# Final combine of the expert outputs: gather split in two phases, new landing buffers, and reordered add and norm steps

A Trainium2 kernel in raw Bass, reviewed for correctness before it was run.

## The reference

~~~python
import jax, jax.numpy as jnp
from jax import lax
import numpy as np
D_MODEL = 1024
BATCH = 1
SEQ = 512
DEPTH = 1
CHUNK = 64
A_HEADS = 8
A_HEAD_DIM = 64
A_WIDTH = A_HEADS * A_HEAD_DIM
A_LEFT_CHUNKS = 8
A_BAND = (A_LEFT_CHUNKS + 1) * CHUNK
REL_CLIP = 128
B_BLOCK = 128
B_GROUPS = 4
B_WIDTH = D_MODEL // 2
B_GROUP_DIM = B_WIDTH // B_GROUPS
C_WIDTH = D_MODEL // 2
C_BLOCKS = 8
C_BLOCK_DIM = C_WIDTH // C_BLOCKS
CONV_WIDTH = 4
LRU_C = 8.0
N_BRANCH = 3
IN_COLS = 3 * A_WIDTH + 2 * B_WIDTH + 2 * C_WIDTH + N_BRANCH * D_MODEL
N_GROUPS = 4
EXPERTS_PER_GROUP = 4
N_EXPERTS = N_GROUPS * EXPERTS_PER_GROUP
TOP_K = 2
D_EXPERT = D_MODEL // 2
EPS = 1e-6
kernel_name = 'hybrid_streaming_gated_trunk'
def rms_norm(x, g):
    x32 = x.astype(jnp.float32)
    y = x32 * lax.rsqrt(jnp.mean(x32 * x32, axis=-1, keepdims=True) + EPS)
    return (y * g.astype(jnp.float32)).astype(x.dtype)
def chunked_rel_attention(q, k, v, rel_bias):
    b, s, _ = q.shape
    nc = s // CHUNK
    shp = (b, nc, CHUNK, A_HEADS, A_HEAD_DIM)
    q = q.reshape(shp)
    pad = ((0, 0), (A_LEFT_CHUNKS, 0), (0, 0), (0, 0), (0, 0))
    kp = jnp.pad(k.reshape(shp), pad)
    vp = jnp.pad(v.reshape(shp), pad)
    k_band = jnp.concatenate([kp[:, j:j + nc] for j in range(A_LEFT_CHUNKS + 1)], axis=2)
    v_band = jnp.concatenate([vp[:, j:j + nc] for j in range(A_LEFT_CHUNKS + 1)], axis=2)
    scores = jnp.einsum('bcqhd,bckhd->bhcqk', q, k_band).astype(jnp.float32) * (A_HEAD_DIM ** -0.5)
    q_pos = A_LEFT_CHUNKS * CHUNK + jnp.arange(CHUNK)
    k_pos = jnp.arange(A_BAND)
    rel = jnp.clip(q_pos[:, None] - k_pos[None, :], -REL_CLIP, REL_CLIP) + REL_CLIP
    bias = rel_bias.astype(jnp.float32)[:, rel]
    key_chunk = jnp.arange(nc)[:, None] - A_LEFT_CHUNKS + k_pos[None, :] // CHUNK
    valid = key_chunk >= 0
    scores = jnp.where(valid[None, None, :, None, :], scores + bias[None, :, None], -1e30)
    probs = jax.nn.softmax(scores, axis=-1).astype(v.dtype)
    out = jnp.einsum('bhcqk,bckhd->bcqhd', probs, v_band)
    return out.reshape(b, s, A_WIDTH)
def chunked_spatial_gating(u, v, norm_g, w_s, b_s):
    b, s, _ = u.shape
    nb = s // B_BLOCK
    u = jax.nn.gelu(u)
    v = rms_norm(jax.nn.gelu(v), norm_g).reshape(b, nb, B_BLOCK, B_GROUPS, B_GROUP_DIM)
    causal = jnp.tril(jnp.ones((B_BLOCK, B_BLOCK), dtype=bool))
    w = jnp.where(causal[None], w_s, jnp.zeros_like(w_s))
    mixed = jnp.einsum('gts,bnsgc->bntgc', w, v) + b_s.T[None, None, :, :, None]
    return u * mixed.reshape(b, s, B_WIDTH)
def causal_depthwise_conv(x, w, bias):
    s = x.shape[1]
    xp = jnp.pad(x, ((0, 0), (CONV_WIDTH - 1, 0), (0, 0)))
    return sum(xp[:, j:j + s] * w[j] for j in range(CONV_WIDTH)) + bias
def block_diag_linear(x, w, bias):
    b, s, _ = x.shape
    y = jnp.einsum('bshi,hij->bshj', x.reshape(b, s, C_BLOCKS, C_BLOCK_DIM), w)
    return y.reshape(b, s, C_WIDTH) + bias
def _lin_rec_combine(left, right):
    a1, b1 = left
    a2, b2 = right
    return a1 * a2, a2 * b1 + b2
def rg_lru(x, w_a, b_a, w_x, b_x, lam):
    r = jax.nn.sigmoid(block_diag_linear(x, w_a, b_a)).astype(jnp.float32)
    i = jax.nn.sigmoid(block_diag_linear(x, w_x, b_x))
    log_a = -LRU_C * r * jax.nn.softplus(-lam.astype(jnp.float32))
    a = jnp.exp(log_a)
    mult = jnp.sqrt(jnp.maximum(-jnp.expm1(2.0 * log_a), 0.0))
    bterm = mult * (i * x).astype(jnp.float32)
    _, h = lax.associative_scan(_lin_rec_combine, (a, bterm), axis=1)
    return h.astype(x.dtype)
def hybrid_mixer(xn, w_in, b_gate, rel_bias, sgu_norm_g, sgu_w, sgu_b, conv_w, conv_b,
                 rg_wa, rg_ba, rg_wx, rg_bx, rg_lambda, w_branch, w_out):
    b, s, _ = xn.shape
    proj = xn @ w_in
    cuts = [A_WIDTH, 2 * A_WIDTH, 3 * A_WIDTH,
            3 * A_WIDTH + B_WIDTH, 3 * A_WIDTH + 2 * B_WIDTH,
            3 * A_WIDTH + 2 * B_WIDTH + C_WIDTH, 3 * A_WIDTH + 2 * B_WIDTH + 2 * C_WIDTH]
    q, k, v, u, sv, xg, xr, gl = jnp.split(proj, cuts, axis=-1)
    a_out = chunked_rel_attention(q, k, v, rel_bias)
    b_out = chunked_spatial_gating(u, sv, sgu_norm_g, sgu_w, sgu_b)
    c_out = jax.nn.gelu(xg) * rg_lru(causal_depthwise_conv(xr, conv_w, conv_b),
                                     rg_wa, rg_ba, rg_wx, rg_bx, rg_lambda)
    gates = jax.nn.sigmoid(gl.reshape(b, s, N_BRANCH, D_MODEL) + b_gate)
    merged = (gates[:, :, 0] * (a_out @ w_branch[0])
              + gates[:, :, 1] * (b_out @ w_branch[1])
              + gates[:, :, 2] * (c_out @ w_branch[2]))
    return merged @ w_out
def hierarchical_moe(x, wg, bg, we, be, w_gate, w_up, w_down):
    b, s, d = x.shape
    xt = x.reshape(b * s, d)
    g_logits = (xt @ wg + bg).astype(jnp.float32)
    g_probs = jax.nn.softmax(g_logits, axis=-1)
    g_idx = jnp.argmax(g_logits, axis=-1)
    g_w = jnp.take_along_axis(g_probs, g_idx[:, None], axis=-1)
    e_logits = (xt @ we + be).astype(jnp.float32).reshape(-1, N_GROUPS, EXPERTS_PER_GROUP)
    e_logits = jnp.take_along_axis(e_logits, g_idx[:, None, None], axis=1)[:, 0]
    e_probs = jax.nn.softmax(e_logits, axis=-1)
    top_p, top_i = lax.top_k(e_probs, TOP_K)
    top_p = top_p / jnp.sum(top_p, axis=-1, keepdims=True)
    expert_id = g_idx[:, None] * EXPERTS_PER_GROUP + top_i
    combine = jnp.sum(jax.nn.one_hot(expert_id, N_EXPERTS, dtype=jnp.float32)
                      * (g_w * top_p)[..., None], axis=1).astype(x.dtype)
    y = jnp.zeros_like(xt)
    for e in range(N_EXPERTS):
        h = jax.nn.silu(xt @ w_gate[e]) * (xt @ w_up[e])
        y = y + combine[:, e:e + 1] * (h @ w_down[e])
    return y.reshape(b, s, d)
def setup_inputs(seed: int = 0) -> dict:
    key = jax.random.key(seed)
    ks = jax.random.split(key, 26)
    f32 = jnp.float32
    L = DEPTH
    def nrm(k, shape, scale):
        return jax.random.normal(k, shape, f32) * scale
    u_lam = jax.random.uniform(ks[14], (L, C_WIDTH), f32, 0.9, 0.999)
    a0 = u_lam ** (1.0 / LRU_C)
    rg_lambda = jnp.log(a0) - jnp.log1p(-a0)
    return {
        'x': nrm(ks[0], (BATCH, SEQ, D_MODEL), 1.0),
        'norm1_g': 1.0 + nrm(ks[1], (L, D_MODEL), 0.02),
        'w_in': nrm(ks[2], (L, D_MODEL, IN_COLS), D_MODEL ** -0.5),
        'b_gate': nrm(ks[3], (L, N_BRANCH, D_MODEL), 0.02),
        'rel_bias': nrm(ks[4], (L, A_HEADS, 2 * REL_CLIP + 1), 0.1),
        'sgu_norm_g': 1.0 + nrm(ks[5], (L, B_WIDTH), 0.02),
        'sgu_w': nrm(ks[6], (L, B_GROUPS, B_BLOCK, B_BLOCK), 0.5 * B_BLOCK ** -0.5),
        'sgu_b': 1.0 + nrm(ks[7], (L, B_GROUPS, B_BLOCK), 0.02),
        'conv_w': nrm(ks[8], (L, CONV_WIDTH, C_WIDTH), CONV_WIDTH ** -0.5),
        'conv_b': nrm(ks[9], (L, C_WIDTH), 0.02),
        'rg_wa': nrm(ks[10], (L, C_BLOCKS, C_BLOCK_DIM, C_BLOCK_DIM), C_BLOCK_DIM ** -0.5),
        'rg_ba': nrm(ks[11], (L, C_WIDTH), 0.02),
        'rg_wx': nrm(ks[12], (L, C_BLOCKS, C_BLOCK_DIM, C_BLOCK_DIM), C_BLOCK_DIM ** -0.5),
        'rg_bx': nrm(ks[13], (L, C_WIDTH), 0.02),
        'rg_lambda': rg_lambda,
        'w_branch': nrm(ks[15], (L, N_BRANCH, A_WIDTH, D_MODEL), A_WIDTH ** -0.5),
        'w_out': nrm(ks[16], (L, D_MODEL, D_MODEL), D_MODEL ** -0.5),
        'norm2_g': 1.0 + nrm(ks[17], (L, D_MODEL), 0.02),
        'router_grp_w': nrm(ks[18], (L, D_MODEL, N_GROUPS), D_MODEL ** -0.5),
        'router_grp_b': nrm(ks[19], (L, N_GROUPS), 0.01),
        'router_exp_w': nrm(ks[20], (L, D_MODEL, N_EXPERTS), D_MODEL ** -0.5),
        'router_exp_b': nrm(ks[21], (L, N_EXPERTS), 0.01),
        'exp_w_gate': nrm(ks[22], (L, N_EXPERTS, D_MODEL, D_EXPERT), D_MODEL ** -0.5),
        'exp_w_up': nrm(ks[23], (L, N_EXPERTS, D_MODEL, D_EXPERT), D_MODEL ** -0.5),
        'exp_w_down': nrm(ks[24], (L, N_EXPERTS, D_EXPERT, D_MODEL), D_EXPERT ** -0.5),
        'final_norm_g': 1.0 + nrm(ks[25], (D_MODEL,), 0.02),
    }
def reference(x, norm1_g, w_in, b_gate, rel_bias, sgu_norm_g, sgu_w, sgu_b, conv_w, conv_b,
              rg_wa, rg_ba, rg_wx, rg_bx, rg_lambda, w_branch, w_out, norm2_g,
              router_grp_w, router_grp_b, router_exp_w, router_exp_b,
              exp_w_gate, exp_w_up, exp_w_down, final_norm_g):
    for l in range(DEPTH):
        xn = rms_norm(x, norm1_g[l])
        x = x + hybrid_mixer(xn, w_in[l], b_gate[l], rel_bias[l], sgu_norm_g[l], sgu_w[l], sgu_b[l],
                             conv_w[l], conv_b[l], rg_wa[l], rg_ba[l], rg_wx[l], rg_bx[l],
                             rg_lambda[l], w_branch[l], w_out[l])
        xn = rms_norm(x, norm2_g[l])
        x = x + hierarchical_moe(xn, router_grp_w[l], router_grp_b[l], router_exp_w[l], router_exp_b[l],
                                 exp_w_gate[l], exp_w_up[l], exp_w_down[l])
    return rms_norm(x, final_norm_g)
_drawn_inputs = setup_inputs
def setup_inputs(seed=0):
    import zlib
    import numpy as np
    out = dict(_drawn_inputs(seed))
    spreads = {}
    factors = {'norm1_g': 2.689,
     'b_gate': 8.0,
     'rel_bias': 7.631,
     'sgu_norm_g': 51.718,
     'sgu_b': 20.055,
     'rg_ba': 48.481,
     'rg_bx': 41.308,
     'router_grp_b': 28.368,
     'router_exp_b': 44.904,
     'final_norm_g': 7.862,
     'conv_b': 4.464,
     'norm2_g': 8.0}
    for name, (base, spread) in spreads.items():
        noise = np.random.default_rng([zlib.crc32(name.encode()), seed]).standard_normal(out[name].shape)
        drawn = base * np.exp(spread * noise) if base else spread * noise
        out[name] = __import__('jax').numpy.asarray(drawn.astype(out[name].dtype))
    for name, factor in factors.items():
        out[name] = (out[name] * factor).astype(out[name].dtype)
    return out
~~~

## The kernel before

This version passed the check below.

Parts that the change does not touch are left out, as marked.

~~~python
from collections import namedtuple
from contextlib import ExitStack
import concourse.bass as bass
from concourse import mybir
F32 = mybir.dt.float32
F32R = mybir.dt.float32r
BF16 = mybir.dt.bfloat16
I32 = mybir.dt.int32
ALU = mybir.AluOpType
ACT = mybir.ActivationFunctionType
AX = mybir.AxisListType
P = 128
TOK = 512
NT = TOK // P
D = 1024
KD = D // P
AW = 512
HEADS = 8
DH = AW // HEADS
CHUNK = 64
NPAIR = AW // P
CLIP = 128
LRU_C = 8.0
CONV = 4
NG = 4
EPG = 4
NE = NG * EPG
DE = D // 2
EPS = 1e-6
NEG = -1e30
Q0, K0, V0, U0, SV0, XG0, XR0, GL0 = (AW * i for i in range(8))
HI_SLOTS = 4
RAW_MIX = 4
AHEAD = 3
PER_PAIR = 5
PER_OUT = 9
B_SV = 0
B_V = 4
B_PAIR = 8
B_GATE = B_PAIR + PER_PAIR * NPAIR
B_OUT = B_GATE + PER_OUT * NPAIR
B_EXP = B_OUT + 8
PER_TILE = 12
PAIRED = 14
XR, KK, QQ, UU, XG = range(PER_PAIR)
BRANCH_ORDER = (2, 1, 0)
PAR_LAM, PAR_CB, PAR_BA, PAR_BX, PAR_CW, PAR_GATE = (NPAIR * n for n in (0, 1, 2, 3, 4, 8))
N_PAR = PAR_GATE + 3 * KD
OVER = 7
MAX_TILES = NE + OVER
SLOT_TILES = MAX_TILES + 1
# ... lines 52 to 56 left out
def build(nc, a, out):
    slots = nc.dram_tensor("slots", [SLOT_TILES * P, D], F32, kind="Internal").ap()
    toep = nc.dram_tensor("toep", [HEADS, P, 3 * P], F32, kind="Internal").ap()
# ... lines 60 to 62 left out
    w_g, w_u, w_d = a["exp_w_gate"][0], a["exp_w_up"][0], a["exp_w_down"][0]
    ctx = ExitStack()
    with ctx:
        def sem(name):
            return ctx.enter_context(nc.semaphore(name))
        def psum(name, shape, dt=F32):
            return ctx.enter_context(nc.psum_tensor(name, shape, dt))
        def sb(stack, name, shape, dt=F32):
            return stack.enter_context(nc.sbuf_tensor(name, shape, dt))
        raw = sb(ctx, "raw", [P, 6, 1024])
        w_hi = sb(ctx, "w_hi", [P, HI_SLOTS, 1024], F32R)
        w_lo = sb(ctx, "w_lo", [P, HI_SLOTS, 1024], F32R)
# ... lines 75 to 77 left out
        minus_half = sb(ctx, "minus_half", [P, 1])
        w_first = sb(ctx, "w_first", [P, 2, NT])
        slot_idx = sb(ctx, "slot_idx", [P, 2 * NT], I32)
        par = sb(ctx, "par", [P, N_PAR])
        chan = sb(ctx, "chan", [P, 8, NPAIR])
        att = sb(ctx, "att", [P, 2, 4])
        macc = sb(ctx, "macc", [P, 2, TOK])
        AREA_A, AREA_B = 30 * 256, 34 * 256
        with ExitStack() as s0:
            sb(s0, "pad_a0", [P, AREA_A + AREA_B])
            x0 = sb(s0, "x0", [P, NT, D])
            x0_sq = sb(s0, "x0_sq", [P, D])
            g1_rows = sb(s0, "g1_rows", [P, D])
        with ExitStack() as s1:
            v_rows = sb(s1, "v_rows", [P, NT, AW])
            bias = sb(s1, "bias", [P, HEADS, 2 * P])
# ... lines 94 to 109 left out
            gu = sb(s1, "gu", [P, TOK])
            sb(s1, "pad_b1", [P, AREA_B - (NT * AW + 4 * P + 4 * P + AW + 2 * NPAIR * P + CONV - 1 + 7 * TOK)])
            br_hi = sb(s1, "br_hi", [P, 3, NPAIR, TOK], F32R)
            br_lo = sb(s1, "br_lo", [P, 3, NPAIR, TOK], F32R)
            xn_hi = sb(s1, "xn_hi", [P, KD, TOK], F32R)
            xn_lo = sb(s1, "xn_lo", [P, KD, TOK], F32R)
        with ExitStack() as s2:
            x_rows = sb(s2, "x_rows", [P, NT, D])
            raw_a = sb(s2, "raw_a", [P, 3, 1024])
            sb(s2, "pad_a2", [P, AREA_A - NT * D - 3 * 1024])
            mg_hi = sb(s2, "mg_hi", [P, KD, TOK], F32R)
            mg_lo = sb(s2, "mg_lo", [P, KD, TOK], F32R)
            sb(s2, "pad_b2", [P, AREA_B - 2 * KD * TOK])
            xn2 = sb(s2, "xn2", [P, NT, D])
            g2_rows = sb(s2, "g2_rows", [P, D])
            gf_rows = sb(s2, "gf_rows", [P, D])
            xn2T = sb(s2, "xn2T", [P, 2, D])
            route = sb(s2, "route", [P, 26, NT * NE])
            tri = sb(s2, "tri", [P, 2, P], BF16)
            picked_bf = sb(s2, "picked_bf", [P, NT, NE], BF16)
            router_w = sb(s2, "router_w", [P, KD, NG + NE])
            router_b = sb(s2, "router_b", [P, NG + NE])
            xT_hi = sb(s2, "xT_hi", [P, KD, P], F32R)
            xT_lo = sb(s2, "xT_lo", [P, KD, P], F32R)
            hT_hi = sb(s2, "hT_hi", [P, DE // P, P], F32R)
            hT_lo = sb(s2, "hT_lo", [P, DE // P, P], F32R)
            silu = sb(s2, "silu", [P, DE])
            hid = sb(s2, "hid", [P, DE])
            y_tile = sb(s2, "y_tile", [P, D])
            raw_c = sb(s2, "raw_c", [P, 4, 1024])
        with ExitStack() as s3:
            sb(s3, "pad_a3", [P, AREA_A + AREA_B])
            sb(s3, "pad_x3", [P, NT * D])
            sb(s3, "pad_g3", [P, 2 * D])
            y_got = sb(s3, "y_got", [P, 4, D])
        with ExitStack() as s5:
            sb(s5, "pad_a5", [P, AREA_A])
            raw_mg = sb(s5, "raw_mg", [P, 8, 1024])
        with ExitStack() as s4:
            sb(s4, "pad_a4", [P, NT * D])
            y_more = sb(s4, "y_more", [P, 4, D])
        gate_buf = raw[:, 4:6, :].rearrange("p a (b n) -> p (a b) n", n=TOK)
        def turned_x(t):
            return ps[:, 2 * t:2 * t + 2, :].rearrange("p a (b n) -> p (a b) n", n=P)
        def macc_of(k):
            return gate_buf[:, 3, :] if k % 2 == 0 else macc[:, 0, :]
        def y_lo(t):
            return y_got[:, t, :]
        def y_hi(t):
            return y_more[:, t, :]
        ps = psum("ps", [P, 8, 512])
        S = {n: sem(n) for n in (
            "x0_sq_done x0_stat x0_rstd x0_norm x0_turned xn_hi_done xn_done "
            "hi_act lo_pool lo_dve w_used taken "
            "ident_done consts_pool consts_dve zero_done zeros_stored "
            "g1_in chan_in diag_in sgu_in relb_in toep_rev toep_out bias_in bias_done route_in g2_in "
            "sgu_raw sguT_ps sguT_done mask_done sv_sq sv_stat sv_rstd sv_done sp_exp sp_done conv_done gates_ps gates_done "
            "decay_done mult_in mult_done aux_taken c_mid b_mid ch bh c_ready b_ready mix_ps "
            "scores_ps biased exped inv_done normed probsT_ps probsT_done out_ps a_hi a_ready "
            "gate_ready wb_taken macc_done mg_hi_done mg_done x_again x2_ps x2_done x2_sq x2_stat x2_rstd xn2_done "
            "xn2T_ps xn2T_done logits_ps gexp_in gexp_done eexp_done picked counts_ps routed scattered tab "
            "x_even_in x_odd_in xT_ps xT_hi_done xT_done silu_done hid_done hT_ps hT_hi_done hT_done y_act y_dve y_even_stored y_odd_stored y_last_stored all_stored "
            "y_got_in y_sum y_sq y_stat y_rstd y_norm y_out dve_chain").split()}
        raw_in = [sem(f"raw_in{s}") for s in range(RAW_MIX)]
        even_in = [sem(f"even_in{s}") for s in range(PER_TILE)]
        odd_in = [sem(f"odd_in{s}") for s in range(PER_TILE)]
        x0_in = [sem(f"x0_in{s}") for s in range(NT)]
        got_in = [sem(f"got_in{s}") for s in range(NT)]
        even_buf = ([raw_a[:, n, :] for n in range(3)] + [raw_c[:, n, :] for n in range(4)] + [raw[:, 4, :]]
                    + [raw_mg[:, 7, :], macc[:, :, :].rearrange("p a n -> p (a n)")] + [xn2T[:, n, :] for n in range(2)])
        odd_buf = [raw[:, n, :] for n in (5, 0, 1, 2, 3)] + [raw_mg[:, n, :] for n in range(7)]
        EVEN, ODD = (even_buf, even_in), (odd_buf, odd_in)
        def raw_buf(b):
            return raw[:, b % RAW_MIX, :] if b < B_EXP else even_buf[b - B_EXP]
        def landed(eng, b):
            if b < B_EXP:
                eng.wait_ge(raw_in[b % RAW_MIX], 16 * (b // RAW_MIX + 1))
            else:
                eng.wait_ge(even_in[b - B_EXP], 16)
        x_even, x_odd, y_even, y_odd = (xn2[:, n, :] for n in range(4))
        At = namedtuple("At", "i here here_count then then_count x x_in x_count y y_free y_count")
        def at_even(q):
            return At(2 * q, EVEN, 16 * q + 16, ODD, 16 * q + 16, x_odd, S["x_odd_in"], 16 * q + 16,
                      y_odd, S["y_odd_stored"], 16 * q)
        def at_odd(q):
            return At(2 * q + 1, ODD, 16 * q + 16, EVEN, 16 * q + 32, x_even, S["x_even_in"], 16 * q + 32,
                      y_even, S["y_even_stored"], 16 * q + 16)
        def at_last(n):
            count = 16 * (PAIRED // 2)
            return At(n + (PAIRED - 1), EVEN, n * 16 + count, EVEN, n * 16 + (count + 16),
                      x_even, S["x_even_in"], n * 16 + (count + 16), y_tile[:, :], S["y_last_stored"], n * 16)
        def loop_block(i, r):
            return i * PER_TILE + (B_EXP + 8 + r - PER_TILE)
        def place(at, r):
            (bufs, sems), count = (at.here, at.here_count) if r < PER_TILE else (at.then, at.then_count)
            return bufs[r % PER_TILE], sems[r % PER_TILE], count
        POOL_TILE = pool_before(8 + PER_TILE) - pool_before(8)
        DVE_TILE = PER_TILE - POOL_TILE
        def lo_wait(eng, b):
            if b < B_EXP:
                eng.wait_ge(S["lo_pool"], b + 1)
            elif on_pool(b - B_EXP):
                eng.wait_ge(S["lo_pool"], B_EXP + pool_before(b - B_EXP + 1))
            else:
                eng.wait_ge(S["lo_dve"], LO_DVE_0 + b - B_EXP + 1 - pool_before(b - B_EXP + 1))
        def lo_wait_loop(eng, i, r):
            tile = r // PER_TILE
            c = 8 + r % PER_TILE
            if on_pool(c):
                eng.wait_ge(S["lo_pool"], i * POOL_TILE + (B_EXP + pool_before(c + 1) + (tile - 1) * POOL_TILE))
            else:
                eng.wait_ge(S["lo_dve"],
                            i * DVE_TILE + (LO_DVE_0 + c + 1 - pool_before(c + 1) + (tile - 1) * DVE_TILE))
# ... lines 223 to 228 left out
        def split_hi_loop(at, r):
            buf, landed_in, count = place(at, r)
            nc.scalar.wait_ge(landed_in, count)
            nc.scalar.wait_ge(S["w_used"], loop_block(at.i, r) - (HI_SLOTS - 1))
            nc.scalar.activation(w_hi[:, (8 + r) % HI_SLOTS, :], buf, ACT.Copy).then_inc(S["hi_act"], 1)
        def split_lo(eng, b):
            eng.wait_ge(S["hi_act"], b + 1)
            eng.tensor_tensor(w_lo[:, b % HI_SLOTS, :], raw_buf(b),
                              w_hi[:, b % HI_SLOTS, :].bitcast(F32), ALU.subtract)\
               .then_inc(S["lo_pool"] if b < B_EXP or on_pool(b - B_EXP) else S["lo_dve"], 1)
        def split_lo_loop(eng, at, r):
            eng.wait_ge(S["hi_act"], loop_block(at.i, r) + 1)
            eng.tensor_tensor(w_lo[:, (8 + r) % HI_SLOTS, :], place(at, r)[0],
                              w_hi[:, (8 + r) % HI_SLOTS, :].bitcast(F32), ALU.subtract)\
               .then_inc(S["lo_pool"] if on_pool(8 + r) else S["lo_dve"], 1)
        def pair_block(j, r):
            return B_PAIR + PER_PAIR * j + r
# ... lines 246 to 249 left out
        def _(sp):
# ... lines 251 to 274 left out
            for j in range(NPAIR):
                for r, c0 in enumerate((XR0, K0, Q0, U0, XG0)):
                    load(pair_block(j, r), cols(c0 + j * P), KD)
                for n in range(j * SLOT_TILES // NPAIR, (j + 1) * SLOT_TILES // NPAIR):
                    sp.dma_start(slots[n * P:(n + 1) * P, :], raw[:, 4, :]).then_inc(S["zeros_stored"], 16)
            for m in range(NPAIR):
                if m == 2:
# ... lines 282 to 307 left out
            sp.wait_ge(S["logits_ps"], NT)
            def load_rows(k, dst, landed_in, turned):
                if turned is not None:
                    sp.wait_ge(S["xT_ps"], turned)
                sp.dma_start(dst, slots[bass.ds(k * P, P), :]).then_inc(landed_in, 16)
            def rows_after(i, places):
                if places is EVEN:
# ... lines 315 to 348 left out
            for r in range(4):
                lo_wait_loop(sp, n_last + (PAIRED - 1), r - PER_TILE)
                load_block(EVEN, r, tile_source(last, last, 8 + r))
            for t in range(NT):
                sp.wait_ge(S["y_norm"], t + 1)
                sp.dma_start(out[0, t * P:(t + 1) * P, :], y_lo(t)).then_inc(S["y_out"], 16)
            sp.wait_ge(S["y_out"], 16 * NT)
        @block.gpsimd
        def _(pool):
# ... lines 358 to 388 left out
            def normalise(jp, u):
                n = 8 * jp + u
                w = P * (u % NT + 1)
                pool.wait_ge(S["inv_done"], n + 1)
                pool.tensor_scalar(probs[:, n % 2, 0:w], probs[:, n % 2, 0:w], att[:, n % 2, 2:3], None,
                                   ALU.mult).then_inc(S["normed"], 1)
            for j in range(NPAIR):
# ... lines 396 to 400 left out
            for m in range(NPAIR):
                n = 0
                for r in range(PER_OUT):
                    b = out_block(m, r)
                    split_lo(pool, b + AHEAD)
                    if m == 0:
                        for _ in range(2 if r % 3 == 2 else 3):
                            if n < 8:
                                normalise(NPAIR - 1, n)
# ... lines 410 to 414 left out
            pool.affine_select(out=tri[:, 0, :], in_=tri[:, 0, :], compare_op=ALU.is_gt, fill=0.0, base=0,
                               pattern=[[1, P]], channel_multiplier=-1).then_inc(S["consts_pool"], 1)
            for r, (base, pattern) in enumerate((
                    (NG, [[0, NT], [-1, NG]]), (NE, [[0, NT], [-1, NE]]),
                    (0, [[P, NE]]), (0, [[1, 8]]), (0, [[1, NE]]))):
# ... lines 420 to 434 left out
            for t in range(NT):
                for k in range(2):
                    pool.indirect_dma_start(
                        slots, bass.IndirectOffsetOnAxis(ap=slot_idx[:, 2 * t + k:2 * t + k + 1], axis=0),
                        xn2[:, t, :], None).then_inc(S["scattered"], 16)
            for r in range(AHEAD, 8 + AHEAD):
                if r < 8:
                    if on_pool(r):
                        split_lo(pool, B_EXP + r)
            for r in range(8, 8 + AHEAD):
                if on_pool(r):
                    split_lo_loop(pool, at_odd(0), r - 8)
            def tile(at):
                for r in range(PER_TILE):
                    if on_pool(8 + r + AHEAD):
                        split_lo_loop(pool, at, r + AHEAD)
            tile(at_odd(0))
            with pool.Fori(1, PAIRED // 2) as q:
                tile(at_even(q))
                tile(at_odd(q))
            pool.wait_ge(S["tab"], 1)
            n_last = pool.value_load(tile_table[0:1, 0:1], min_val=NE - PAIRED + 1, max_val=MAX_TILES - PAIRED + 1)
            tiles = n_last + (PAIRED - 1)
            with pool.Fori(1, n_last) as n:
                tile(at_last(n))
            if on_pool(8 + AHEAD):
                split_lo_loop(pool, at_last(n_last), AHEAD)
            pool.wait_ge(S["all_stored"], 1)
            for t in range(NT):
                for k, dst in enumerate((y_lo(t), y_hi(t))):
                    pool.indirect_dma_start(
                        dst, None, slots,
                        bass.IndirectOffsetOnAxis(ap=slot_idx[:, 2 * t + k:2 * t + k + 1], axis=0))\
                        .then_inc(got_in[t], 16)
            for t in range(NT):
                pool.wait_ge(S["y_stat"], t + 1)
                pool.tensor_tensor(stat[:, 7, t:t + 1], stat[:, 6, t:t + 1], minus_half[:, :], ALU.pow)\
                    .then_inc(S["y_rstd"], 1)
        @block.scalar
        def _(act):
            act.dma_start(g1_rows[:, :], a["norm1_g"][0:1, :].broadcast_to([P, D])).then_inc(S["g1_in"], 16)
            act.dma_start(probs[0:HEADS, 1, 0:2 * CLIP + 1], a["rel_bias"][0]).then_inc(S["relb_in"], 16)
            act.dma_start(sgu_g_sb[:, :], a["sgu_norm_g"][0:1, :].broadcast_to([P, AW])).then_inc(S["sgu_in"], 16)
            act.dma_start(sgu_b_sb[:, :, :].rearrange("p g t -> p (g t)"),
                          a["sgu_b"].rearrange("a g t -> a (g t)").broadcast_to([P, 4 * P]))\
               .then_inc(S["sgu_in"], 16)
            act.dma_start(gu[:, :].rearrange("t (g s) -> t g s", g=4), a["sgu_w"][0].rearrange("g t s -> t g s"))\
               .then_inc(S["sgu_raw"], 16)
            for r, src in ((PAR_LAM, a["rg_lambda"]), (PAR_CB, a["conv_b"]), (PAR_BA, a["rg_ba"]),
                           (PAR_BX, a["rg_bx"]), (PAR_CW, a["conv_w"][0]), (PAR_GATE, a["b_gate"][0])):
                n = src.shape[0] * src.shape[1] // P
                act.dma_start(gx[r:r + n, 0:P], src.rearrange("a (c p) -> (a c) p", p=P)).then_inc(S["chan_in"], 16)
            act.wait_ge(S["consts_dve"], 2)
            for w, dst in (("rg_wa", wa_diag), ("rg_wx", wx_diag)):
                for h in range(2):
                    act.dma_start(dst[h * 64:(h + 1) * 64, :, h * 64:(h + 1) * 64],
                                  a[w][0].rearrange("(c h) i j -> h i c j", h=2)[h]).then_inc(S["diag_in"], 16)
            for t in range(NT):
                act.wait_ge(x0_in[t], 16)
                if t > 0:
                    act.wait_ge(S["x0_sq_done"], t)
# ... lines 496 to 513 left out
            for t in range(NT):
                act.wait_ge(S["taken"], t + 1)
                if t > 0:
                    act.wait_ge(S["sv_sq"], t)
                else:
                    act.wait_ge(S["sguT_done"], 1)
                act.activation(gx[:, :], sv_rows[:, t, :], ACT.Square, accum_out=stat[:, 2, t:t + 1])\
# ... lines 521 to 540 left out
            def a_out_hi(jp):
                act.wait_ge(S["out_ps"], 8 * (jp + 1))
                act.activation(br_hi[:, 0, jp, :], ps[:, 7, :], ACT.Copy).then_inc(S["a_hi"], 1)
            def take(b, dst, func):
                act.wait_ge(S["w_used"], b + 1)
                act.activation(dst, ps[:, b % 2, :], func).then_inc(S["taken"], 1)
            def c_hi(j):
                act.wait_ge(S["c_mid"], j + 1)
# ... lines 549 to 672 left out
            def xT_hi_part(n):
                act.wait_ge(S["xT_ps"], n)
                act.activation(xT_hi[:, :, :].rearrange("p k n -> p (k n)"),
                               ps[:, 3:5, :].rearrange("p a n -> p (a n)"), ACT.Copy)\
                   .then_inc(S["xT_hi_done"], 1)
            def silu_part(used):
                act.wait_ge(S["w_used"], used)
                act.activation(silu[:, :], ps[:, 0, :], ACT.Silu).then_inc(S["silu_done"], 1)
            def hT_hi_part(n):
                act.wait_ge(S["hT_ps"], n)
                act.activation(hT_hi[:, :, :].rearrange("p k n -> p (k n)"), ps[:, 2, :], ACT.Copy)\
                   .then_inc(S["hT_hi_done"], 1)
            def y_part(used, at):
                n = at.i
                act.wait_ge(S["w_used"], used)
                act.wait_ge(at.y_free, at.y_count)
                act.activation(at.y[:, 0:512], ps[:, 5, :], ACT.Copy).then_inc(S["y_act"], 1)
                act.wait_ge(S["y_act"], n + 1)
                act.wait_ge(S["y_dve"], n + 1)
                act.dma_start(slots[bass.ds((n - 1) * P, P), :], at.y).then_inc(at.y_free, 16)
            for name in ("y_even_stored", "y_odd_stored", "y_last_stored"):
                act.sem_inc(S[name], 16)
            act.sem_inc(S["y_act"], 1)
            xT_hi_part(1)
            for r in range(8):
                if r + AHEAD < 8:
                    split_hi(B_EXP + r + AHEAD)
                elif r + AHEAD == 8:
                    split_hi_loop(at_odd(0), 0)
                else:
                    split_hi_loop(at_odd(0), r + AHEAD - 8)
                if r == 4:
                    silu_part(B_EXP + 4)
            xT_hi_part(2)
            def tile(at):
                i = at.i
                for r in range(PER_TILE):
                    split_hi_loop(at, r + AHEAD)
                    if r == 4:
                        act.wait_ge(S["hid_done"], i)
                        silu_part(loop_block(i, 4))
                    if r == 5:
                        hT_hi_part(i)
                    if r == 9:
                        xT_hi_part(i + 2)
                y_part(loop_block(i, PER_TILE), at)
            tile(at_odd(0))
            with act.Fori(1, PAIRED // 2) as q:
                tile(at_even(q))
                tile(at_odd(q))
            act.wait_ge(S["tab"], 1)
            n_last = act.value_load(tile_table[0:1, 0:1], min_val=NE - PAIRED + 1, max_val=MAX_TILES - PAIRED + 1)
            tiles = n_last + (PAIRED - 1)
            with act.Fori(1, n_last) as n:
                tile(at_last(n))
            hT_hi_part(tiles)
            split_hi_loop(at_last(n_last), AHEAD)
            y_part(loop_block(tiles, 4), at_last(n_last))
            act.wait_ge(S["y_even_stored"], 16 * (PAIRED // 2 + 1))
            act.wait_ge(S["y_odd_stored"], 16 * (PAIRED // 2))
            act.wait_ge(S["y_last_stored"], n_last * 16 + 16)
            act.sem_inc(S["all_stored"], 1)
            for t in range(NT):
                act.wait_ge(S["y_sum"], 2 * t + 2)
                if t > 0:
                    act.wait_ge(S["y_sq"], t)
                act.activation(xn2[:, 0, :], y_lo(t), ACT.Square, accum_out=stat[:, 6, t:t + 1])\
                   .then_inc(S["y_sq"], 1)
        @block.tensor
        def _(pe):
            def three(dst, hi_l, lo_l, hi_r, lo_r, start, stop):
                pe.matmul(dst, hi_l, hi_r, start=start, stop=False)
                pe.matmul(dst, hi_l, lo_r, start=False, stop=False)
                return pe.matmul(dst, lo_l, hi_r, start=False, stop=stop)
            def w(b, part):
                return (w_hi, w_lo)[part][:, b % HI_SLOTS, :]
            pe.wait_ge(S["ident_done"], 2)
            for t in range(NT):
                pe.wait_ge(S["x0_norm"], t + 1)
                for k in range(KD):
                    mm = pe.transpose(ps[:, 2 * t + k // 4, (k % 4) * P:(k % 4 + 1) * P], x0[:, t, k * P:(k + 1) * P], ident[:, :])
                mm.then_inc(S["x0_turned"], 1)
            pe.wait_ge(S["xn_done"], NT)
            pe.wait_ge(S["chan_in"], 96)
            pe.transpose(ps[:, 6, 0:N_PAR], gx[0:N_PAR, 0:P], ident[0:N_PAR, 0:N_PAR])
            pe.wait_ge(S["sgu_raw"], 16)
            for g in range(4):
                mm = pe.transpose(ps[:, 7, g * P:(g + 1) * P], gu[:, g * P:(g + 1) * P], ident[:, :])
            mm.then_inc(S["sguT_ps"], 1)
            def rows_block(b, kp, lhs_hi, lhs_lo, bank):
                lo_wait(pe, b)
# ... lines 764 to 782 left out
            PIECES = ((0, 1, 2), (3, 4, 5), (6, 7))
# ... lines 784 to 822 left out
            for j in range(NPAIR):
                for r in range(PER_PAIR):
                    b = pair_block(j, r)
                    lo_wait(pe, b)
                    pe.wait_ge(S["taken"], b - 1 if b >= B_PAIR + 2 else 4)
                    for piece, ks in enumerate(PIECES):
                        cols_piece(b, b % 2, ks)
# ... lines 830 to 933 left out
            def turn_x(rows, landed_in, count):
                pe.wait_ge(landed_in, count)
                for k in range(KD):
                    mm = pe.transpose(ps[:, 3 + k // 4, (k % 4) * P:(k % 4 + 1) * P],
                                      rows[:, k * P:(k + 1) * P], ident[:, :])
                mm.then_inc(S["xT_ps"], 1)
            def turn_h(n):
                pe.wait_ge(S["hid_done"], n)
                for k in range(DE // P):
                    mm = pe.transpose(ps[:, 2, k * P:(k + 1) * P], hid[:, k * P:(k + 1) * P], ident[:, :])
                mm.then_inc(S["hT_ps"], 1)
            def expert_block(slot, bank, k0, n_k, hi, lo):
                for kk in range(2):
# ... lines 947 to 951 left out
            turn_x(x_even, S["x_even_in"], 16)
            pe.wait_ge(S["xT_done"], 1)
            for r in range(8):
                lo_wait(pe, B_EXP + r)
                expert_block(r % HI_SLOTS, r // 4, 2 * (r % 4), KD, xT_hi, xT_lo)
            turn_x(x_odd, S["x_odd_in"], 16)
            def tile(at):
                i = at.i
                for r in range(PER_TILE):
                    if r == 0:
                        pe.wait_ge(S["xT_done"], i + 1)
                        pe.wait_ge(S["silu_done"], i)
                    if r == 4:
                        turn_h(i)
                    if r == 8:
                        turn_x(at.x, at.x_in, at.x_count)
                        pe.wait_ge(S["hT_done"], i)
                    lo_wait_loop(pe, i, r)
                    slot = (8 + r) % HI_SLOTS
# ... lines 971 to 983 left out
            turn_h(tiles)
            pe.wait_ge(S["hT_done"], tiles)
            pe.wait_ge(S["y_act"], tiles)
            pe.wait_ge(S["y_dve"], tiles)
            for r in range(4):
                lo_wait_loop(pe, tiles, r)
                expert_block((8 + r) % HI_SLOTS, 5 + r // 2, 2 * (r % 2), DE // P, hT_hi, hT_lo)
        @block.vector
        def _(dve):
# ... lines 993 to 1041 left out
            link(dve.scalar_tensor_tensor(out=acc, in0=acc, scalar=2.0, in1=mag, op0=ALU.mult, op1=ALU.add))
            dve.tensor_scalar(chan[:, 2, :], acc, LRU_C, None, ALU.mult).then_inc(S["sp_done"], 1)
            link(dve.tensor_scalar(chan[:, 3, :], acc, -LRU_C, None, ALU.mult))
            link(dve.memset(xrT[:, 0:CONV - 1], 0.0))
# ... lines 1046 to 1094 left out
            def recurrence_in(j):
# ... lines 1096 to 1099 left out
                link(dve.scalar_tensor_tensor(out=rgate[:, :], in0=conv[:, :], scalar=1.0, in1=rgate[:, :],
                                              op0=ALU.add, op1=ALU.mult))
                dve.tensor_scalar(rgate[:, :], rgate[:, :], 0.0, None, ALU.max).then_inc(S["mult_in"], 1)
            def recurrence(j):
                dve.wait_ge(S["mult_done"], j + 1)
# ... lines 1105 to 1217 left out
            def spread(x, *shape):
                return x.unsqueeze(2).to_broadcast([P, *shape])
            def first_of(dst, x, best, weight, scratch, top, n):
                link(dve.tensor_tensor(scratch, x, spread(best, NT, n), ALU.is_equal))
                link(dve.tensor_tensor(scratch, scratch, weight, ALU.mult))
# ... lines 1223 to 1278 left out
            link(dve.tensor_reduce(s_first, late, AX.X, ALU.min))
            link(dve.tensor_scalar(s_first, s_first, far, None, ALU.add))
            link(dve.tensor_tensor(late, slot, sel1, ALU.mult))
            link(dve.tensor_reduce(s_second, late, AX.X, ALU.max))
            idx = slot_idx[:, :].rearrange("p (t k) -> p t k", k=2)
            dve.tensor_copy(idx[:, :, 0:1], s_first.unsqueeze(2))
            dve.tensor_copy(idx[:, :, 1:2], s_second.unsqueeze(2)).then_inc(S["routed"], 1)
            link(dve.tensor_scalar(late[:, 0, 0:1], upto[:, NE - 1:NE], float(NE - PAIRED + 1), None, ALU.add))
            dve.tensor_copy(tile_table[:, 0:1], late[:, 0, 0:1])
            dve.tensor_copy(tile_table[:, 1:NE + 1], count16)
# ... lines 1289 to 1292 left out
            link(dve.tensor_reduce(row(3, 8), over, AX.X, ALU.add))
            link(dve.tensor_scalar(row(3, 8), row(3, 8), float(NE - 1), None, ALU.min))
            dve.tensor_copy(tile_table[:, NE + 1:NE + 9], row(3, 8)).then_inc(S["tab"], 1)
            comb = row(12, NT, NE)
# ... lines 1297 to 1302 left out
            link(dve.tensor_tensor(comb, comb, spread(scale_t, NT, NE), ALU.mult))
            for k, s in enumerate((s_first, s_second)):
                link(dve.tensor_tensor(late, slot, spread(s, NT, NE), ALU.is_equal))
                link(dve.tensor_tensor(late, late, comb, ALU.mult))
                link(dve.tensor_reduce(w_first[:, k, :], late, AX.X, ALU.add))
            def xT_lo_part(n):
                dve.wait_ge(S["xT_hi_done"], n)
                dve.tensor_tensor(xT_lo[:, :, :].rearrange("p k n -> p (k n)"),
                                  ps[:, 3:5, :].rearrange("p a n -> p (a n)"),
                                  xT_hi[:, :, :].rearrange("p k n -> p (k n)").bitcast(F32), ALU.subtract)\
                   .then_inc(S["xT_done"], 1)
            def hT_lo_part(n):
                dve.wait_ge(S["hT_hi_done"], n)
                dve.tensor_tensor(hT_lo[:, :, :].rearrange("p k n -> p (k n)"), ps[:, 2, :],
                                  hT_hi[:, :, :].rearrange("p k n -> p (k n)").bitcast(F32), ALU.subtract)\
                   .then_inc(S["hT_done"], 1)
            def hidden(used, n):
                dve.wait_ge(S["w_used"], used)
                dve.wait_ge(S["silu_done"], n)
                dve.tensor_tensor(hid[:, :], silu[:, :], ps[:, 1, :], ALU.mult).then_inc(S["hid_done"], 1)
            xT_lo_part(1)
            for r in range(AHEAD, 8):
# ... lines 1325 to 1331 left out
            def tile(at):
                i = at.i
                for r in range(PER_TILE):
                    if not on_pool(8 + r + AHEAD):
                        split_lo_loop(dve, at, r + AHEAD)
                    if r == 5:
                        hT_lo_part(i)
                    if r == 8:
                        dve.wait_ge(S["hT_ps"], i)
                        hidden(loop_block(i, 8), i + 1)
                    if r == 9:
                        xT_lo_part(i + 2)
                dve.wait_ge(S["w_used"], loop_block(i, PER_TILE))
                dve.wait_ge(at.y_free, at.y_count)
                dve.tensor_copy(at.y[:, 512:1024], ps[:, 6, :]).then_inc(S["y_dve"], 1)
            tile(at_odd(0))
            with dve.Fori(1, PAIRED // 2) as q:
                tile(at_even(q))
                tile(at_odd(q))
            dve.wait_ge(S["tab"], 1)
            n_last = dve.value_load(tile_table[0:1, 0:1], min_val=NE - PAIRED + 1, max_val=MAX_TILES - PAIRED + 1)
            tiles = n_last + (PAIRED - 1)
            with dve.Fori(1, n_last) as n:
                tile(at_last(n))
            hT_lo_part(tiles)
            if not on_pool(8 + AHEAD):
                split_lo_loop(dve, at_last(n_last), AHEAD)
            dve.wait_ge(S["w_used"], loop_block(tiles, 4))
            dve.wait_ge(S["y_last_stored"], n_last * 16)
            dve.tensor_copy(y_tile[:, 512:1024], ps[:, 6, :]).then_inc(S["y_dve"], 1)
            for t in range(NT):
                dve.wait_ge(got_in[t], 32)
                dve.scalar_tensor_tensor(out=y_lo(t), in0=y_lo(t), scalar=w_first[:, 0, t:t + 1],
                                         in1=x_rows[:, t, :], op0=ALU.mult, op1=ALU.add)\
                   .then_inc(S["y_sum"], 1)
                dve.wait_ge(S["y_sum"], 2 * t + 1)
                dve.scalar_tensor_tensor(out=y_lo(t), in0=y_hi(t), scalar=w_first[:, 1, t:t + 1],
                                         in1=y_lo(t), op0=ALU.mult, op1=ALU.add).then_inc(S["y_sum"], 1)
            for t in range(NT):
                dve.wait_ge(S["y_sq"], t + 1)
                dve.tensor_scalar(stat[:, 6, t:t + 1], stat[:, 6, t:t + 1], 1.0 / D, EPS, ALU.mult, ALU.add)\
                   .then_inc(S["y_stat"], 1)
                dve.wait_ge(S["y_rstd"], t + 1)
                dve.scalar_tensor_tensor(out=y_lo(t), in0=y_lo(t), scalar=stat[:, 7, t:t + 1],
                                         in1=gf_rows[:, :], op0=ALU.mult, op1=ALU.mult)\
                   .then_inc(S["y_norm"], 1)
_INS = ("x", "norm1_g", "w_in", "b_gate", "rel_bias", "sgu_norm_g", "sgu_w", "sgu_b", "conv_w", "conv_b",
        "rg_wa", "rg_ba", "rg_wx", "rg_bx", "rg_lambda", "w_branch", "w_out", "norm2_g", "router_grp_w",
        "router_grp_b", "router_exp_w", "router_exp_b", "exp_w_gate", "exp_w_up", "exp_w_down", "final_norm_g")
def kernel(**inputs):
    import numpy as np
    import concourse.bacc as bacc
    from concourse.bass_utils import run_bass_kernel_spmd
    nc = bacc.Bacc("TRN2", target_bir_lowering=False, num_devices=1)
    arrays, args = {}, {}
    for name in _INS:
        x = np.ascontiguousarray(inputs[name])
        arrays[f"in_{name}"] = x
        args[name] = nc.dram_tensor(f"in_{name}", x.shape, mybir.dt.from_np(x.dtype), kind="ExternalInput").ap()
    out = nc.dram_tensor("out", (1, TOK, D), F32, kind="ExternalOutput").ap()
    build(nc, args, out)
    r = run_bass_kernel_spmd(nc, [arrays], core_ids=[0])
    return r.results[0]["out"]
~~~

## The change

The tail of the kernel gathers two expert rows per token, adds them to the residual and applies the final norm. The change starts the lower-slot gathers once every tile but the last is stored, so they run under the last tile's store, and issues the higher-slot gathers after that store. Gathered rows now land in the `raw_mg` and `raw` weight buffers that only odd tiles used. The vector engine adds the first rows early, then interleaves each second add with the previous token tile's norm.

~~~diff
--- before.py
+++ after.py
@@ -137,27 +137,19 @@
             hid = sb(s2, "hid", [P, DE])
             y_tile = sb(s2, "y_tile", [P, D])
             raw_c = sb(s2, "raw_c", [P, 4, 1024])
         with ExitStack() as s3:
-            sb(s3, "pad_a3", [P, AREA_A + AREA_B])
-            sb(s3, "pad_x3", [P, NT * D])
-            sb(s3, "pad_g3", [P, 2 * D])
-            y_got = sb(s3, "y_got", [P, 4, D])
-        with ExitStack() as s5:
-            sb(s5, "pad_a5", [P, AREA_A])
-            raw_mg = sb(s5, "raw_mg", [P, 8, 1024])
-        with ExitStack() as s4:
-            sb(s4, "pad_a4", [P, NT * D])
-            y_more = sb(s4, "y_more", [P, 4, D])
+            sb(s3, "pad_a3", [P, AREA_A])
+            raw_mg = sb(s3, "raw_mg", [P, 8, 1024])
         gate_buf = raw[:, 4:6, :].rearrange("p a (b n) -> p (a b) n", n=TOK)
         def turned_x(t):
             return ps[:, 2 * t:2 * t + 2, :].rearrange("p a (b n) -> p (a b) n", n=P)
         def macc_of(k):
             return gate_buf[:, 3, :] if k % 2 == 0 else macc[:, 0, :]
         def y_lo(t):
-            return y_got[:, t, :]
+            return raw_mg[:, t, :]
         def y_hi(t):
-            return y_more[:, t, :]
+            return raw_mg[:, 4 + t, :] if t < 3 else raw[:, 0, :]
         ps = psum("ps", [P, 8, 512])
         S = {n: sem(n) for n in (
             "x0_sq_done x0_stat x0_rstd x0_norm x0_turned xn_hi_done xn_done "
             "hi_act lo_pool lo_dve w_used taken "
@@ -167,9 +159,9 @@
             "decay_done mult_in mult_done aux_taken c_mid b_mid ch bh c_ready b_ready mix_ps "
             "scores_ps biased exped inv_done normed probsT_ps probsT_done out_ps a_hi a_ready "
             "gate_ready wb_taken macc_done mg_hi_done mg_done x_again x2_ps x2_done x2_sq x2_stat x2_rstd xn2_done "
             "xn2T_ps xn2T_done logits_ps gexp_in gexp_done eexp_done picked counts_ps routed scattered tab "
-            "x_even_in x_odd_in xT_ps xT_hi_done xT_done silu_done hid_done hT_ps hT_hi_done hT_done y_act y_dve y_even_stored y_odd_stored y_last_stored all_stored "
+            "x_even_in x_odd_in xT_ps xT_hi_done xT_done silu_done hid_done hT_ps hT_hi_done hT_done y_act y_dve y_even_stored y_odd_stored y_last_stored before_last_stored all_stored "
             "y_got_in y_sum y_sq y_stat y_rstd y_norm y_out dve_chain").split()}
         raw_in = [sem(f"raw_in{s}") for s in range(RAW_MIX)]
         even_in = [sem(f"even_in{s}") for s in range(PER_TILE)]
         odd_in = [sem(f"odd_in{s}") for s in range(PER_TILE)]
@@ -458,15 +450,19 @@
             with pool.Fori(1, n_last) as n:
                 tile(at_last(n))
             if on_pool(8 + AHEAD):
                 split_lo_loop(pool, at_last(n_last), AHEAD)
+            def gather(k, dst, t):
+                pool.indirect_dma_start(
+                    dst, None, slots,
+                    bass.IndirectOffsetOnAxis(ap=slot_idx[:, 2 * t + k:2 * t + k + 1], axis=0))\
+                    .then_inc(got_in[t], 16)
+            pool.wait_ge(S["before_last_stored"], 1)
+            for t in range(NT):
+                gather(0, y_lo(t), t)
             pool.wait_ge(S["all_stored"], 1)
             for t in range(NT):
-                for k, dst in enumerate((y_lo(t), y_hi(t))):
-                    pool.indirect_dma_start(
-                        dst, None, slots,
-                        bass.IndirectOffsetOnAxis(ap=slot_idx[:, 2 * t + k:2 * t + k + 1], axis=0))\
-                        .then_inc(got_in[t], 16)
+                gather(1, y_hi(t), t)
             for t in range(NT):
                 pool.wait_ge(S["y_stat"], t + 1)
                 pool.tensor_tensor(stat[:, 7, t:t + 1], stat[:, 6, t:t + 1], minus_half[:, :], ALU.pow)\
                     .then_inc(S["y_rstd"], 1)
@@ -726,15 +722,17 @@
             with act.Fori(1, n_last) as n:
                 tile(at_last(n))
             hT_hi_part(tiles)
             split_hi_loop(at_last(n_last), AHEAD)
-            y_part(loop_block(tiles, 4), at_last(n_last))
             act.wait_ge(S["y_even_stored"], 16 * (PAIRED // 2 + 1))
             act.wait_ge(S["y_odd_stored"], 16 * (PAIRED // 2))
+            act.wait_ge(S["y_last_stored"], n_last * 16)
+            act.sem_inc(S["before_last_stored"], 1)
+            y_part(loop_block(tiles, 4), at_last(n_last))
             act.wait_ge(S["y_last_stored"], n_last * 16 + 16)
             act.sem_inc(S["all_stored"], 1)
             for t in range(NT):
-                act.wait_ge(S["y_sum"], 2 * t + 2)
+                act.wait_ge(S["y_sum"], NT + t + 1)
                 if t > 0:
                     act.wait_ge(S["y_sq"], t)
                 act.activation(xn2[:, 0, :], y_lo(t), ACT.Square, accum_out=stat[:, 6, t:t + 1])\
                    .then_inc(S["y_sq"], 1)
@@ -1359,23 +1357,28 @@
             dve.wait_ge(S["w_used"], loop_block(tiles, 4))
             dve.wait_ge(S["y_last_stored"], n_last * 16)
             dve.tensor_copy(y_tile[:, 512:1024], ps[:, 6, :]).then_inc(S["y_dve"], 1)
             for t in range(NT):
-                dve.wait_ge(got_in[t], 32)
+                dve.wait_ge(got_in[t], 16)
                 dve.scalar_tensor_tensor(out=y_lo(t), in0=y_lo(t), scalar=w_first[:, 0, t:t + 1],
                                          in1=x_rows[:, t, :], op0=ALU.mult, op1=ALU.add)\
                    .then_inc(S["y_sum"], 1)
-                dve.wait_ge(S["y_sum"], 2 * t + 1)
-                dve.scalar_tensor_tensor(out=y_lo(t), in0=y_hi(t), scalar=w_first[:, 1, t:t + 1],
-                                         in1=y_lo(t), op0=ALU.mult, op1=ALU.add).then_inc(S["y_sum"], 1)
-            for t in range(NT):
+            def last_norm(t):
                 dve.wait_ge(S["y_sq"], t + 1)
                 dve.tensor_scalar(stat[:, 6, t:t + 1], stat[:, 6, t:t + 1], 1.0 / D, EPS, ALU.mult, ALU.add)\
                    .then_inc(S["y_stat"], 1)
                 dve.wait_ge(S["y_rstd"], t + 1)
                 dve.scalar_tensor_tensor(out=y_lo(t), in0=y_lo(t), scalar=stat[:, 7, t:t + 1],
                                          in1=gf_rows[:, :], op0=ALU.mult, op1=ALU.mult)\
                    .then_inc(S["y_norm"], 1)
+            for t in range(NT):
+                dve.wait_ge(got_in[t], 32)
+                dve.wait_ge(S["y_sum"], t + 1)
+                dve.scalar_tensor_tensor(out=y_lo(t), in0=y_hi(t), scalar=w_first[:, 1, t:t + 1],
+                                         in1=y_lo(t), op0=ALU.mult, op1=ALU.add).then_inc(S["y_sum"], 1)
+                if t > 0:
+                    last_norm(t - 1)
+            last_norm(NT - 1)
 _INS = ("x", "norm1_g", "w_in", "b_gate", "rel_bias", "sgu_norm_g", "sgu_w", "sgu_b", "conv_w", "conv_b",
         "rg_wa", "rg_ba", "rg_wx", "rg_bx", "rg_lambda", "w_branch", "w_out", "norm2_g", "router_grp_w",
         "router_grp_b", "router_exp_w", "router_exp_b", "exp_w_gate", "exp_w_up", "exp_w_down", "final_norm_g")
 def kernel(**inputs):
~~~

## The check

The check is the build for the chip, then a run in the instruction-level simulator with its race detector on. The run must end, and the outputs must be finite and agree with the reference within bounds. The ways it can end:

A. it passes
B. a data race: two accesses to the same memory (SBUF, PSUM or DRAM) that nothing orders, a PSUM bank conflict among them
C. a semaphore race: a wait that different increments can meet, or an increment or clear that is not ordered with a wait and can change what the wait sees
D. deadlock or hang: instructions wait on each other for ever, whether the build finds the cycle, the simulator stops, or the run times out
E. NaN or inf turns up in an output or on the way
F. wrong values: finite, but they differ from the reference by more than the check allows
G. a read of memory that was never written or still holds another tile's data, or an access out of bounds
H. the build refuses the kernel: no space, an operand or instruction that the hardware rules do not allow, or a check of the builder such as low-precision accumulation
I. the chip stops the program with an error

## The review, before the run

**Landing buffers.** `raw_mg` keeps its old offset, `AREA_A` = 7680, under the renamed stack. `y_lo` takes `raw_mg` 0..3, which are `odd_buf[5..8]`. `y_hi` takes `raw_mg` 4..6 (`odd_buf[9..11]`) and `raw[:, 0, :]` (`odd_buf[1]`). It avoids `raw_mg[:, 7, :]`, which is `even_buf[8]`.

The last tile to read ODD is `at_odd(6)`, i = 13. After it, `at_last` uses EVEN only. `n_last` is at least 3, so at least two full tiles follow. The splits of tile 13 reach PE through `lo_wait_loop`, and ACT through `w_used` in `y_part`. ACT then raises `before_last_stored`, so the early gathers come after those reads. `x_rows`, `y_tile`, `hT_*` and the EVEN buffers do not overlap the new places.

**Counts before the early gather.**
- `y_even_stored` is 16 + 7·16 = 128, the value waited for.
- `y_odd_stored` is 16 + 6·16 = 112, the value waited for.
- `y_last_stored` is 16 + 16·(n_last − 1) = 16·n_last before the last `y_part`, and 16 more after it.

PE needs `y_act` to reach `tiles`, which holds before the last `y_part`. Moving the waits in front of that `y_part` therefore closes no cycle.

**DRAM rows.** The early gather runs beside the store of tile `tiles - 1`. `s_first` comes from a `min` reduction and `s_second` from a `max` over the chosen slots. A token's two experts differ, and each tile holds one expert, so the lower slot lies in a strictly earlier tile. The rows read are already stored, and the values are right. The source operand is nevertheless the whole of `slots`. A detector that takes the whole operand instead of the indexed rows would report a race with the last store. The runtime-offset loads and stores of the tile loop show that runtime slices of `slots` are accepted there, but they do not settle the indirect case.

**`got_in[t]`, the place to trust least.** Before, both gathers of one t added 16 and DVE waited only for 32, the sum of everything issued. Now `gather(0, y_lo(t), t)` and `gather(1, y_hi(t), t)` still both add to `got_in[t]`, but DVE has a new intermediate `dve.wait_ge(got_in[t], 16)`.

Nothing makes Pool wait for the first gather before it issues the second; it waits only for `all_stored`. That signal depends on the last `y_dve`, which DVE raises before it reaches this wait, so it does not order the second gather after the wait. Both DMAs can be in flight together, and the second one's increments can help meet 16. For example, 10 completions from the first and 6 from the second satisfy the wait while part of `y_lo(t)` is still stale.

The Trainium skill, "DMA: Bandwidth & Descriptors", describes this case: completions of a later DMA fill the count of an earlier one, and sharing a queue does not order completions. In `raw_in`, `even_in`, `odd_in` and `x0_in` the kernel keeps one semaphore per landing slot. The likely simulated timing, with the first gathers finishing under the store, does not supply an ordering edge. Only a detector that treats one Pool queue as completing in order would accept it. A separate semaphore for the second gathers would close it.

**Add and norm.** DVE alone raises `y_sum`: NT first adds, then NT second adds. `t + 1` and ACT's `NT + t + 1` both name the right instruction. `last_norm(t - 1)` waits for `y_sq` ≥ t. ACT can produce that, since DVE has already issued NT + t + 1 sums. Pool follows `y_stat` and answers with `y_rstd`. No cycle was found. `y_lo(t)` is overwritten only after the Square has read it, and `out` is stored only after `y_norm`.

**Rest.** Shapes are [128, 1024] everywhere. Every landing buffer is fully written by its gather, and SBUF demand does not grow. Arithmetic per element is unchanged.

Chances: A 31%, B 17%, C 45%, D 2%, E 1%, F 2%, G 1%, H 1%, I 0%.

Forecast: C

## The result

The version failed with a semaphore race.

~~~text
SemaphoreRace: Pool (I-1128) increments semaphore 242:got_in0 from 16 to 32 and is not ordered after DVE (I-6366)'s wait for it >= 16, which can be met by Pool (I-1115) (incremented it to 16) and also by this update: on hardware the wait may pass after either.
~~~

## The repair

A later version passed the same check. Against the failing version:

~~~diff
--- before.py
+++ after.py
@@ -155,24 +155,24 @@
             "hi_act lo_pool lo_dve w_used taken "
             "ident_done consts_pool consts_dve zero_done zeros_stored "
             "g1_in chan_in diag_in sgu_in relb_in toep_rev toep_out bias_in bias_done route_in g2_in "
             "sgu_raw sguT_ps sguT_done mask_done sv_sq sv_stat sv_rstd sv_done sp_exp sp_done conv_done gates_ps gates_done "
             "decay_done mult_in mult_done aux_taken c_mid b_mid ch bh c_ready b_ready mix_ps "
             "scores_ps biased exped inv_done normed probsT_ps probsT_done out_ps a_hi a_ready "
             "gate_ready wb_taken macc_done mg_hi_done mg_done x_again x2_ps x2_done x2_sq x2_stat x2_rstd xn2_done "
             "xn2T_ps xn2T_done logits_ps gexp_in gexp_done eexp_done picked counts_ps routed scattered tab "
             "x_even_in x_odd_in xT_ps xT_hi_done xT_done silu_done hid_done hT_ps hT_hi_done hT_done y_act y_dve y_even_stored y_odd_stored y_last_stored before_last_stored all_stored "
-            "y_got_in y_sum y_sq y_stat y_rstd y_norm y_out dve_chain").split()}
+            "y_sum y_sq y_stat y_rstd y_norm y_out dve_chain").split()}
         raw_in = [sem(f"raw_in{s}") for s in range(RAW_MIX)]
         even_in = [sem(f"even_in{s}") for s in range(PER_TILE)]
         odd_in = [sem(f"odd_in{s}") for s in range(PER_TILE)]
         x0_in = [sem(f"x0_in{s}") for s in range(NT)]
-        got_in = [sem(f"got_in{s}") for s in range(NT)]
+        got_in = [[sem(f"got{k}_in{t}") for t in range(NT)] for k in range(2)]
         even_buf = ([raw_a[:, n, :] for n in range(3)] + [raw_c[:, n, :] for n in range(4)] + [raw[:, 4, :]]
                     + [raw_mg[:, 7, :], macc[:, :, :].rearrange("p a n -> p (a n)")] + [xn2T[:, n, :] for n in range(2)])
         odd_buf = [raw[:, n, :] for n in (5, 0, 1, 2, 3)] + [raw_mg[:, n, :] for n in range(7)]
         EVEN, ODD = (even_buf, even_in), (odd_buf, odd_in)
         def raw_buf(b):
             return raw[:, b % RAW_MIX, :] if b < B_EXP else even_buf[b - B_EXP]
         def landed(eng, b):
             if b < B_EXP:
                 eng.wait_ge(raw_in[b % RAW_MIX], 16 * (b // RAW_MIX + 1))
@@ -449,19 +449,19 @@
             tiles = n_last + (PAIRED - 1)
             with pool.Fori(1, n_last) as n:
                 tile(at_last(n))
             if on_pool(8 + AHEAD):
                 split_lo_loop(pool, at_last(n_last), AHEAD)
             def gather(k, dst, t):
                 pool.indirect_dma_start(
                     dst, None, slots,
                     bass.IndirectOffsetOnAxis(ap=slot_idx[:, 2 * t + k:2 * t + k + 1], axis=0))\
-                    .then_inc(got_in[t], 16)
+                    .then_inc(got_in[k][t], 16)
             pool.wait_ge(S["before_last_stored"], 1)
             for t in range(NT):
                 gather(0, y_lo(t), t)
             pool.wait_ge(S["all_stored"], 1)
             for t in range(NT):
                 gather(1, y_hi(t), t)
             for t in range(NT):
                 pool.wait_ge(S["y_stat"], t + 1)
                 pool.tensor_tensor(stat[:, 7, t:t + 1], stat[:, 6, t:t + 1], minus_half[:, :], ALU.pow)\
@@ -1352,32 +1352,32 @@
             with dve.Fori(1, n_last) as n:
                 tile(at_last(n))
             hT_lo_part(tiles)
             if not on_pool(8 + AHEAD):
                 split_lo_loop(dve, at_last(n_last), AHEAD)
             dve.wait_ge(S["w_used"], loop_block(tiles, 4))
             dve.wait_ge(S["y_last_stored"], n_last * 16)
             dve.tensor_copy(y_tile[:, 512:1024], ps[:, 6, :]).then_inc(S["y_dve"], 1)
             for t in range(NT):
-                dve.wait_ge(got_in[t], 16)
+                dve.wait_ge(got_in[0][t], 16)
                 dve.scalar_tensor_tensor(out=y_lo(t), in0=y_lo(t), scalar=w_first[:, 0, t:t + 1],
                                          in1=x_rows[:, t, :], op0=ALU.mult, op1=ALU.add)\
                    .then_inc(S["y_sum"], 1)
             def last_norm(t):
                 dve.wait_ge(S["y_sq"], t + 1)
                 dve.tensor_scalar(stat[:, 6, t:t + 1], stat[:, 6, t:t + 1], 1.0 / D, EPS, ALU.mult, ALU.add)\
                    .then_inc(S["y_stat"], 1)
                 dve.wait_ge(S["y_rstd"], t + 1)
                 dve.scalar_tensor_tensor(out=y_lo(t), in0=y_lo(t), scalar=stat[:, 7, t:t + 1],
                                          in1=gf_rows[:, :], op0=ALU.mult, op1=ALU.mult)\
                    .then_inc(S["y_norm"], 1)
             for t in range(NT):
-                dve.wait_ge(got_in[t], 32)
+                dve.wait_ge(got_in[1][t], 16)
                 dve.wait_ge(S["y_sum"], t + 1)
                 dve.scalar_tensor_tensor(out=y_lo(t), in0=y_hi(t), scalar=w_first[:, 1, t:t + 1],
                                          in1=y_lo(t), op0=ALU.mult, op1=ALU.add).then_inc(S["y_sum"], 1)
                 if t > 0:
                     last_norm(t - 1)
             last_norm(NT - 1)
 _INS = ("x", "norm1_g", "w_in", "b_gate", "rel_bias", "sgu_norm_g", "sgu_w", "sgu_b", "conv_w", "conv_b",
         "rg_wa", "rg_ba", "rg_wx", "rg_bx", "rg_lambda", "w_branch", "w_out", "norm2_g", "router_grp_w",
         "router_grp_b", "router_exp_w", "router_exp_b", "exp_w_gate", "exp_w_up", "exp_w_down", "final_norm_g")
~~~

## Which parts matter

Each of these was run through the same check:

- only the part of the repair at lines 164 to 164 (from `"y_got_in y_sum y_sq y_stat y_rstd y_norm y_out dve_chain").split()}`) of the failing version: failed with a semaphore race, as before
- the repair without its part at lines 164 to 164 (from `"y_got_in y_sum y_sq y_stat y_rstd y_norm y_out dve_chain").split()}`) of the failing version: passed the check

## Why

**The fault.** Two gathers add to one semaphore, and a wait names the value that either one alone can supply. `gather` ends in `.then_inc(got_in[t], 16)` whatever `k` is. Pool therefore raises `got_in[t]` by 16 for `gather(0, y_lo(t), t)` and by 16 again for `gather(1, y_hi(t), t)`. DVE's new first loop waits at half of that total: `dve.wait_ge(got_in[t], 16)`.

**Why it was legal before.** Both gathers of one `t` also shared `got_in[t]`, but the only wait was `dve.wait_ge(got_in[t], 32)`. Two increments of 16 are all that ever reach that semaphore, so 32 needs both. Splitting the gathers into two phases gave DVE a need for the first one alone, and the shared count cannot express that.

**The tool's message.** It names `got_in0`, so t = 0 in each of the three loops involved.
- I-1115 took the count to 16. By code order it is `gather(0, y_lo(0), 0)`.
- I-1128 took it from 16 to 32, which is `gather(1, y_hi(0), 0)`.
- I-6366 is DVE's wait for 16 in the first-add loop.

By the message, the second gather is not ordered after this wait. Pool issues it behind `pool.wait_ge(S["all_stored"], 1)`. ACT raises that after the last store, and the last `y_part` issues its store behind `y_dve`. DVE gives its last `y_dve` increment in the `tensor_copy` into `y_tile`, which stands in code before the wait on `got_in[t]`. The chain therefore leaves DVE one step too early and carries nothing about the wait.

Pool's next wait on DVE is `pool.wait_ge(S["y_stat"], t + 1)`, which comes after all four second gathers. No other edge runs from the wait to the second gather. In the simulated run the first gather did bring the count to 16. The check still objects, because the second update could have met the wait too.

**What repairs it.** Four lines work together:
- `got_in` becomes `[[sem(f"got{k}_in{t}") for t in range(NT)] for k in range(2)]`;
- the increment becomes `.then_inc(got_in[k][t], 16)`;
- the first wait becomes `dve.wait_ge(got_in[0][t], 16)`;
- the second wait becomes `dve.wait_ge(got_in[1][t], 16)`.

Each semaphore now receives one increment of 16, and each wait names its full total. Only the named gather can satisfy it. This cures the fault: the wait now implies that the rows it guards have landed.

Dropping the name `y_got_in` has nothing to do with it. That part alone failed as before, and the repair without it passed. The four lines were not run separately. They depend on one another, since `got_in` becomes a nested list.

**What the evidence settles beyond this.** The repaired version keeps the early gathers, the new landing buffers, the moved waits in ACT and the interleaved norm, and it passed. The check thus accepts the early gather beside the last tile's store. The runs do not show whether it follows the indexed rows of `slots` or has another reason. Another cure would be to make Pool wait on the first add's `y_sum` before the second gather; that could delay the gathers and was not run.

## On a chip

It can do harm on a chip: the Trainium skill, "DMA: Bandwidth & Descriptors", says each engine adds to the semaphore as its own share lands and reports stale data when two DMAs in flight shared one. If a first gather were still unfinished when its second one ran, DVE could add `y_lo(t)` before all its rows had arrived. The second gather is issued only after the last tile's store has landed, so the window may be rare; no chip run of this kernel is shown.

## The review in hindsight

The review was right. The deciding step was to set the new wait for 16 against every increment of `got_in[t]` and then ask what holds the second gather back. It followed `all_stored` to the last `y_dve`, saw that DVE raises it "before it reaches this wait", and concluded that no edge orders the second gather after the wait. The message says the same of I-1128 and I-6366.

It also refused to let the likely timing count as order. The run bears this out: the first gather did bring the count to 16, and the check still objected.

The data race that the review spelled out turned on how the detector treats the indirect source `slots`. The review left that open, and the repaired version passed with the early gather in place.

One step claimed more than the printed code shows. "each tile holds one expert, so the lower slot lies in a strictly earlier tile" depends on the slot computation, much of which is left out. The later pass is consistent with it but does not prove it.

## What to carry to other kernels

When one wait for the total is split into a wait for a part and a wait for the rest, list every increment that can reach the semaphore and ask whether a later one can meet the earlier wait. If the later DMA is not ordered after that wait, and nothing makes its engine wait for the first DMA before it issues the later one, give each DMA its own semaphore and wait for its full count, or add the missing order. The issue order of the two DMAs on one engine and a long gap in simulated time do not count as that ordering. A chain of signals gives that ordering only if it leaves the waiting engine after the wait, not before it.
